# A change to a kernel

A Trainium2 kernel in raw Bass. Each change is traced through the code before it is run; then its result is given, and at the end why.

## The inputs

From the reference program:

~~~python
D_MODEL = 1024
BATCH = 1
SEQ = 512
DEPTH = 2
DEC_BATCH = 8
DEC_SEQ = 4
PAST_LEN = 4096
PAGE_SIZE = 128
MIX_WIDTH = D_MODEL
HG_HEADS = 4
HG_DK = MIX_WIDTH // 2 // HG_HEADS
HG_DV = HG_DK
RT_HEADS = 4
RT_DK = MIX_WIDTH // 2 // RT_HEADS
RT_DV = RT_DK
HG_W = HG_HEADS * HG_DK
RT_W = RT_HEADS * RT_DK
PROJ_COLS = 4 * HG_W + 4 * RT_W
SPLITS = [HG_W, 2 * HG_W, 3 * HG_W, 4 * HG_W, 4 * HG_W + RT_W, 4 * HG_W + 2 * RT_W, 4 * HG_W + 3 * RT_W]
N_META = 16
CHUNK = 64
CONV_W = 3
D_FF = 2816
ROPE_BASE = 10000.0
LN_EPS = 1e-5
F_EPS = 1e-6
ALPHA = (2 * DEPTH) ** 0.25
BETA = (8 * DEPTH) ** -0.25
kernel_name = 'hymba_hgrn2_retention_convffn_step'
_drawn_inputs = setup_inputs
def setup_inputs(seed: int = 0) -> dict:
    key = jax.random.key(seed)
    ks = jax.random.split(key, 24)
    f32 = jnp.float32
    def nrm(k, shape, s):
        return jax.random.normal(k, shape, f32) * s
    col_scale = jnp.concatenate([jnp.ones((2 * HG_W,), f32), jnp.full((HG_W,), BETA, f32), jnp.ones((HG_W,), f32),
                                 jnp.ones((2 * RT_W,), f32), jnp.full((RT_W,), BETA, f32), jnp.ones((RT_W,), f32)])
    return {
        'x_prompt': nrm(ks[0], (BATCH, SEQ, D_MODEL), 1.0),
        'x_sample': nrm(ks[1], (DEC_BATCH, DEC_SEQ, D_MODEL), 1.0),
        'state_hgrn': nrm(ks[2], (DEPTH, DEC_BATCH, HG_HEADS, HG_DK, HG_DV), 0.5),
        'state_ret': nrm(ks[3], (DEPTH, DEC_BATCH, RT_HEADS, RT_DK, RT_DV), 1.0),
        'state_conv': nrm(ks[4], (DEPTH, DEC_BATCH, CONV_W - 1, D_FF), 1.0),
        'meta_tokens': nrm(ks[5], (N_META, D_MODEL), 1.0),
        'emb_ln_g': 1.0 + nrm(ks[6], (D_MODEL,), 0.02),
        'emb_ln_b': nrm(ks[7], (D_MODEL,), 0.02),
        'lb_logits': nrm(ks[8], (DEPTH, HG_W), 0.5),
        'w_in': nrm(ks[9], (DEPTH, D_MODEL, PROJ_COLS), D_MODEL ** -0.5) * col_scale,
        'hg_norm_g': 1.0 + nrm(ks[10], (DEPTH, HG_W), 0.02),
        'rt_gn_g': 1.0 + nrm(ks[11], (DEPTH, RT_W), 0.02),
        'rt_gn_b': nrm(ks[12], (DEPTH, RT_W), 0.02),
        'w_o': nrm(ks[13], (DEPTH, MIX_WIDTH, D_MODEL), MIX_WIDTH ** -0.5 * BETA),
        'ln1_g': 1.0 + nrm(ks[14], (DEPTH, D_MODEL), 0.02),
        'ln1_b': nrm(ks[15], (DEPTH, D_MODEL), 0.02),
        'w_a': nrm(ks[16], (DEPTH, D_MODEL, D_FF), D_MODEL ** -0.5),
        'w_b': nrm(ks[17], (DEPTH, D_MODEL, D_FF), D_MODEL ** -0.5),
        'conv_w': nrm(ks[18], (DEPTH, CONV_W, D_FF), CONV_W ** -0.5),
        'conv_b': nrm(ks[19], (DEPTH, D_FF), 0.02),
        'w_down': nrm(ks[20], (DEPTH, D_FF, D_MODEL), D_FF ** -0.5 * BETA),
        'ln2_g': 1.0 + nrm(ks[21], (DEPTH, D_MODEL), 0.02),
        'ln2_b': nrm(ks[22], (DEPTH, D_MODEL), 0.02),
    }
def setup_inputs(seed=0):
    import zlib
    import numpy as np
    out = dict(_drawn_inputs(seed))
    spreads = {}
    factors = {'hg_norm_g': 8.0, 'rt_gn_g': 8.0, 'rt_gn_b': 8.0, 'conv_b': 8.0}
    for name, (base, spread) in spreads.items():
        noise = np.random.default_rng([zlib.crc32(name.encode()), seed]).standard_normal(out[name].shape)
        drawn = base * np.exp(spread * noise) if base else spread * noise
        out[name] = __import__('jax').numpy.asarray(drawn.astype(out[name].dtype))
    for name, factor in factors.items():
        out[name] = (out[name] * factor).astype(out[name].dtype)
    return out
~~~

## The kernel

This version passes the check below. Parts that the changes do not touch are left out, as marked.

~~~python
from contextlib import ExitStack
import concourse.bass as bass
import numpy as np
from concourse import mybir
F32 = mybir.dt.float32
F16 = mybir.dt.float16
ALU = mybir.AluOpType
ACT = mybir.ActivationFunctionType
P = 128
D_MODEL = 1024
DEPTH = 2
SEQ = 512
N_META = 16
# ... lines 14 to 22 left out
TP = N_META + SEQ
TS = DEC_BATCH * DEC_SEQ
T = TP + TS
HALF = T // 2
KT = D_MODEL // P
# ... lines 28 to 42 left out
TT5 = 5
R5 = T - 4 * P
TAIL = TP - 4 * P
# ... lines 46 to 53 left out
SCR_LN = (2, 1, 1)
# ... lines 55 to 59 left out
OT_LAYER = 2 + HEADS + 2 * HEADS
# ... lines 61 to 71 left out
def const_tables():
    cols, n = const_columns()
    tab = np.zeros((P, n), np.float32)
# ... lines 75 to 118 left out
class Scratch:
    def __init__(self, base, *done):
        self.full, self.bank = base[0], [base[1], base[2]]
        for d in done:
            self.full, self.bank = self.full + d[0], [self.bank[0] + d[1], self.bank[1] + d[2]]
    def job(self, bank):
        free = self.bank[bank]
        self.full, self.bank[bank] = self.full + 1, free + 1
        return self.full, free
def hybrid_decoder_step(nc, x_prompt, x_sample, state_hgrn, state_ret, state_conv, meta_tokens, emb_ln_g, emb_ln_b,
# ... lines 129 to 131 left out
    cols, n_const = const_columns()
# ... lines 133 to 148 left out
    with ExitStack() as ctx:
        def sb(name, shape, dt=F32):
            return ctx.enter_context(nc.sbuf_tensor(name, shape, dt))
        def sem(name):
            return ctx.enter_context(nc.semaphore(name))
        tab = sb("tab", [P, n_const])
        X = sb("X", [P, KT, T])
# ... lines 156 to 165 left out
        Fb, T1, T2, T3, B, Q, QS, QD, KE, E, V, G = (
# ... lines 167 to 174 left out
        PTR = part(RT_OFF[-1] + TAIL)
        SQ, R, TO = part(T), part(T), part(T)
        assert at[0] <= FT * T - D_FF
        CIN = shared[0:2 * DEC_BATCH, FT * T - D_FF:FT * T]
# ... lines 179 to 185 stand in the diff
        PTS = sb("PTS", [C, TP])
        PTSS = sb("PTSS", [TS, TS])
        RSB = sb("RSB", [P, P])
        KVS = sb("KVS", [P, TS])
# ... lines 190 to 197 left out
        CW2 = sb("CW2", [P, DEPTH * FT])
        LBT, OMLB = sb("LBT", [P, DEPTH * HEADS]), sb("OMLB", [P, DEPTH * HEADS])
        LE = sb("LE", [P, 6, HEADS])
# ... lines 201 to 206 stand in the diff
        decay_at, eps_at = cols["decay"][0], cols["eps"][0]
# ... lines 208 to 214 stand in the diff
        half_used = sem("half_used")
        acc_full = sem("acc_full")
        acc_read = [sem(f"acc_read{s}") for s in range(2)]
        scr_full = sem("scr_full")
        scr_read = [sem(f"scr_read{s}") for s in range(2)]
        ot_full, ot_read = sem("ot_full"), sem("ot_read")
# ... lines 221 to 227 stand in the diff
        ew_ready, v_ready, g_raw, g_clamped, g_sig, g_ready = (
            sem(n) for n in ("ew_ready", "v_ready", "g_raw", "g_clamped", "g_sig", "g_ready"))
        tok_ready, vx_ready, pts_ready, states_ready = sem("tok_ready"), sem("vx_ready"), sem("pts_ready"), sem("states_ready")
        decays_used = sem("decays_used")
        sn_decayed, e_ready = sem("sn_decayed"), sem("e_ready")
        sn_ready, s0_in, sn_stored, fin_stored, fin_ready = (
            sem("sn_ready"), sem("s0_in"), sem("sn_stored"), sem("fin_stored"), sem("fin_ready"))
        o_copied, oc_ready, hsq_ready, hr_ready = sem("o_copied"), sem("oc_ready"), sem("hsq_ready"), sem("hr_ready")
        to_ready, oh_ready, ol_ready = sem("to_ready"), sem("oh_ready"), sem("ol_ready")
        cin_in, cst_ready, a_ready, conv_ready, gelu_ready = (
# ... lines 238 to 244 stand in the diff
            return tuple(s + l * n for s, n in zip(SCR_START, SCR_LAYER))
        def scr_hg(l, p):
            return Scratch(base(l), SCR_LN, tuple(p * n for n in SCR_HG))
        def scr_rt(l, p):
            return Scratch(base(l), SCR_LN, tuple(HEADS * n for n in SCR_HG), tuple(p * n for n in SCR_RT))
        def scr_cin(l):
            return scr_rt(l, HEADS)
        def scr_ln1(l):
            return Scratch(tuple(scr_rt(l, HEADS).job(0)[:1]) + tuple(scr_rt(l, HEADS).bank), (0, 1, 0))
        def scr_cout(l):
            s = scr_ln1(l)
            return Scratch((s.full, *s.bank), SCR_LN)
        def bcast(ap, n):
            return ap.unsqueeze(2).to_broadcast([ap.shape[0], ap.shape[1], n])
        def level_halves(n, src=None):
            h, end = LEVELS[n], TP // (2 * LEVELS[n]) * 2 * LEVELS[n]
            v = (Z[:, n, 0:end] if src is None else src[:, 0:end]).rearrange("p (b t) -> p b t", t=2 * h)
            return v[:, :, 0:h], v[:, :, h:2 * h]
        block = ctx.enter_context(nc.Block())
        @block.sync
# ... lines 265 to 275 stand in the diff
                    sp.dma_start(dst, src).then_inc(stage_full[s], 16)
            def unit(s):
                return stage[:, s, :].rearrange("p (k c) -> p k c", k=KT)
            def load_sections(s, j, l, p, sections):
                load(s, j, [(unit(s)[:, :, P * n:P * n + P], w_in_v[:, ds(l * KT, KT), ds(p * P + sec * HEADS * P, P)])
                            for n, sec in enumerate(sections)])
            def load_columns(s, j, l, w, c):
                load(s, j, [(unit(s)[:, k:k + KT // 2, :], w[:, ds(l * KT + k, KT // 2), ds(c, 2 * P)])
                            for k in (0, KT // 2)])
# ... lines 285 to 288 left out
            sp.wait_ge(scr_full, 1)
            with sp.Fori(0, DEPTH) as l:
# ... lines 291 to 303 left out
                with sp.Fori(0, KT) as m:
# ... lines 305 to 307 left out
        def _(pool):
            for n, counter in enumerate((fin_stored, sn_stored, cso_stored)):
                pool.dma_start(unread[0:1, n:n + 1], consts[0:1, 0:1]).then_inc(counter, 16)
            nc.gpsimd.memset(PTS[:, :], 0.0).then_inc(pts_zero, 1)
            def move(ready, out, src, done):
# ... lines 313 to 323 stand in the diff
                move((ot_full, ot_done), S0b, s0_v[ds(l * SEQS + p, DEC_BATCH, HEADS)].rearrange("b k v -> k b v"), s0_in)
                pool.wait_ge(tok_ready, hh + 1)
                nc.gpsimd.tensor_tensor(VX[:, :, :], KVTS[:, 1:2, :].to_broadcast([TS, DEC_BATCH, P]), bcast(seqm[0:TS, :], P),
                                        ALU.mult).then_inc(vx_ready, 1)
                if kind == 0:
                    pool.wait_ge(s0_in, 16 * (hh + 1))
                    pool.wait_ge(sn_stored, 16 + 16 * hh)
                    nc.gpsimd.tensor_tensor(SNb, S0b, bcast(E[:, TP + DEC_SEQ - 1:T:DEC_SEQ], P), ALU.mult).then_inc(sn_decayed, 1)
# ... lines 332 to 347 stand in the diff
        @block.tensor
        def _(pe):
            mm = nc.tensor.matmul
            def transpose_params():
                pe.wait_ge(consts_in, 16)
                pe.wait_ge(params_in, 16 * N_PARAM_DMAS)
                for b, (at_, n) in enumerate(((0, ROWS01), (P, ROWS01), (2 * P, ROWS2))):
# ... lines 355 to 363 stand in the diff
                        pe.wait_ge(scr_read[bank], free)
                        for k in range(4):
# ... lines 366 to 377 stand in the diff
                    mm(SCR[:, h, 0:HALF], ones_ln, S2[:, h * HALF:(h + 1) * HALF], start=True, stop=True).then_inc(scr_full, 1)
            def products(acc, s, width, col, wk, xh, xl, xk, n, first, final, wait_k=None, between=()):
                for k in range(n):
# ... lines 381 to 391 left out
            def gemm_tile(l, j, s, c, half_tile, xh, xl, wait_k=None, between=()):
# ... lines 393 to 395 left out
                products(c, s, 2 * P, c * P, lambda k: k, xh, xl, 0, KT, True, True, wait_k, between).then_inc(acc_full, 1)
            def job(scr, bank):
                _, free = scr.job(bank)
                pe.wait_ge(scr_read[bank], free)
            def hg_steps(l, p, scr, slots):
# ... lines 401 to 407 left out
                def scores(n):
                    bank, first, second = HG_JOBS[n]
# ... lines 410 to 421 left out
                    last.then_inc(scr_full, 1)
                def transposes(n):
# ... lines 424 to 438 left out
                    last.then_inc(scr_full, 1)
                def state_steps(n):
# ... lines 441 to 447 left out
                    last.then_inc(scr_full, 1)
                def output(c):
                    if c == 0:
# ... lines 451 to 453 left out
                        pe.wait_ge(ot_read, 1 + l * OT_LAYER + 1 + p)
# ... lines 455 to 459 left out
                    if c == NC - 1:
                        sample_output(QD).then_inc(ot_full, 1)
                def mean_square(bank):
# ... lines 463 to 466 left out
                    mm(SCR[:, bank, 0:b - a], ones_h, SQ[:, a:b], start=True, stop=True).then_inc(scr_full, 1)
# ... lines 468 to 488 left out
            def rt_steps(l, p, scr):
                hh = l * 2 * HEADS + HEADS + p
                def transposes(bank, src):
# ... lines 492 to 497 left out
                    last.then_inc(scr_full, 1)
                def rest_transposes():
# ... lines 500 to 503 left out
                    last.then_inc(scr_full, 1)
                def scores(n):
# ... lines 506 to 512 left out
                    last.then_inc(scr_full, 1)
                def final_state():
# ... lines 515 to 519 left out
                    last.then_inc(scr_full, 1)
                def output(h):
                    if h == 0:
                        pe.wait_ge(pts_ready, hh + 1)
                        pe.wait_ge(s0_in, 16 * (hh + 1))
                        pe.wait_ge(ot_read, 1 + l * OT_LAYER + 1 + HEADS + 2 * p)
# ... lines 526 to 532 left out
                    if h == 1:
                        sample_output(QS).then_inc(ot_full, 1)
                def centre(bank):
# ... lines 536 to 539 left out
                    mm(SCR[:, bank, 0:b - a], center, SQ[:, a:b], start=True, stop=True).then_inc(scr_full, 1)
                def variance():
                    pe.wait_ge(hsq_ready, hh + 1)
                    pe.wait_ge(ot_read, 1 + l * OT_LAYER + 2 + HEADS + 2 * p)
                    mm(OT[:, 0, 0:SPLIT], ones_h, SQ[:, 0:SPLIT], start=True, stop=True)
                    mm(OT[:, 1, 0:REST], ones_h, SQ[:, SPLIT:T], start=True, stop=True).then_inc(ot_full, 1)
# ... lines 546 to 560 left out
            def conv_states(l):
# ... lines 562 to 565 left out
                last.then_inc(scr_full, 1)
            def output_projection(l, steps):
# ... lines 568 to 574 left out
                for slot, step in steps:
                    if slot // 2 >= 2 * (KT - 1):
                        step()
                conv_states(l)
                for c in range(2):
                    products(c, 0, 2 * P, c * P, lambda k: KT - 1, OH, OL, KT - 1, 1, False, True,
                             (ol_ready, (l + 1) * 2 * HEADS)).then_inc(acc_full, 1)
                for n in range(2, 8):
# ... lines 583 to 590 stand in the diff
                group(l, HEADS, hg_steps(l, HEADS - 1, scr_hg(l, HEADS - 1), HG_SLOTS_RT))
                with pe.Fori(0, HEADS - 1) as p:
                    group(l, p + HEADS + 1, rt_steps(l, p, scr_rt(l, p)))
                output_projection(l, rt_steps(l, HEADS - 1, scr_rt(l, HEADS - 1)))
                norm_stats(2 * l + 1, l * OT_LAYER + OT_LAYER - 1, scr_ln1(l))
# ... lines 596 to 601 left out
                for q in range(6):
                    bank = 1 - q % 2
                    _, free = scr.job(bank)
                    pe.wait_ge(scr_read[bank], free)
                    for f in range(4 * q, min(4 * q + 4, FT)):
                        last = nc.tensor.transpose(SCR[0:18, bank, (f - 4 * q) * P:(f - 4 * q + 1) * P], CSB[:, f, :], ident)
                    last.then_inc(scr_full, 1)
                with pe.Fori(0, KT // 2) as q:
                    for c in range(2):
                        j = l * SLOT_UNITS + 21 + 2 * q + c
                        pe.wait_ge(acc_read[c], 1 + l * ACC_TILES + D_TILE // 2 + q)
                        for s in range(2):
                            pe.wait_ge(w_lo[s], 1 + j + 1)
# ... lines 615 to 621 stand in the diff
                n = P if i < 4 else R5
                for q in range(2):
                    _, free = scr.job(q)
                    pe.wait_ge(scr_read[q], free)
                    for k in range(4):
                        last = nc.tensor.transpose(SCR[0:n, q, k * P:(k + 1) * P], X[:, 4 * q + k, i * P:i * P + n], ident)
                    last.then_inc(scr_full, 1)
# ... lines 629 to 635 stand in the diff
                loads.append((rows[CONV_W * FT:ROWS01, l, :], conv_b[l].rearrange("(f p) -> f p", p=P)))
            norms = [(emb_ln_g, emb_ln_b)] + [pr for l in range(DEPTH) for pr in ((ln1_g[l], ln1_b[l]), (ln2_g[l], ln2_b[l]))]
            for n, pr in enumerate(norms):
                for h, src in enumerate(pr):
                    loads.append((rows[16 * n + 8 * h:16 * n + 8 * h + 8, 2, :], src.rearrange("(k p) -> k p", p=P)))
            for at_, src in ((ROW_HG, hg_norm_g), (ROW_RG, rt_gn_g), (ROW_RB, rt_gn_b), (ROW_LB, lb_logits)):
                loads.append((rows[at_:at_ + 8, 2, :], src.rearrange("l (h p) -> (l h) p", p=P)))
# ... lines 643 to 648 stand in the diff
                f(WH[:, s, 0:width], stage[:, s, 0:width], ACT.Copy, scale=W_SCALE).then_inc(w_hi[s], 1)
            def squares(n, m, y):
                act.wait_ge(y_ready, y)
                act.wait_ge(sq_used, 1 + n * KT + m)
                src = X[:, m, :] if isinstance(m, int) else X[:, ds(m, 1), :].rearrange("p o t -> p (o t)")
                f(SQT[:, 0:T], src, ACT.Square).then_inc(sq_ready, 1)
# ... lines 655 to 669 stand in the diff
                    f(X[:, m, :], X[:, m, :], ACT.Identity, scale=g, bias=b).then_inc(ln_out, 1)
            def sigmoid(buf, width, done):
                f(buf[:, 0:width], buf[:, 0:width], ACT.Exp, scale=-1.0)
                act.drain()
# ... lines 674 to 676 left out
            def read_acc(buf, c, tile, done):
                act.wait_ge(acc_full, 1 + tile + 1)
                f(halves(buf[:, 0:T]), ACC[:, c, :, 0:HALF], ACT.Copy, scale=INV_W).then_inc(acc_read[c], 1)
                if done is not None:
                    act.drain().then_inc(done, 1)
            def hg_gate(l, p):
# ... lines 683 to 687 left out
                f(T3[:, 0:T], T1[:, 0:T], ACT.Ln, bias=1.0, scale=LBT[:, ds(n, 1)]).then_inc(lnf_parts, 1)
# ... lines 689 to 691 left out
                f(Fb[:, 0:T], Fb[:, 0:T], ACT.Copy, scale=OMLB[:, ds(n, 1)]).then_inc(k_ready, 1)
# ... lines 693 to 701 left out
            def hg_query(l, p):
# ... lines 703 to 706 left out
                f(E[:, 0:T], B[:, 0:T], ACT.Exp).then_inc(e_ready, 1)
# ... lines 708 to 710 left out
            def hg_a(l, p, scr):
                for bank, dst in ((1, KTOK), (0, VTOK)):
                    full, _ = scr.job(bank)
                    act.wait_ge(scr_full, full)
                    f(dst[0:C, 0:4 * P], SCR[0:C, bank, :], ACT.Copy).then_inc(scr_read[bank], 1)
                full, _ = scr.job(1)
                act.wait_ge(scr_full, full)
# ... lines 718 to 721 left out
                last.then_inc(scr_read[1], 1)
                full, _ = scr.job(0)
                act.wait_ge(scr_full, full)
                f(KVTS[:, :, :], SCR[0:TS, 0, 0:2 * P].rearrange("p (n v) -> p n v", n=2), ACT.Copy).then_inc(scr_read[0], 1)
                act.drain().then_inc(tok_ready, 1)
            def hg_c(l, p):
                act.wait_ge(ot_full, l * OT_LAYER + 2 + p)
                f(SQ[:, 0:SPLIT], OT[:, 0, 0:SPLIT], ACT.Square)
                f(SQ[:, SPLIT:T], OT[:, 1, 0:REST], ACT.Square).then_inc(hsq_ready, 1)
            def high_output(row, hh):
                act.wait_ge(to_ready, hh + 1)
                f(OH[:, ds(row, 1), :].rearrange("p o t -> p (o t)"), TO[:, :], ACT.Copy).then_inc(oh_ready, 1)
            eps_h = tab[:, eps_at + 5:eps_at + 6]
            def hg_d(l, p, scr):
                hh = l * 2 * HEADS + p
                act.wait_ge(g_ready, hh + 1)
                for bank, (a, b) in enumerate(((0, SPLIT), (SPLIT, T))):
                    full, _ = scr.job(bank)
                    act.wait_ge(scr_full, full)
                    f(R[:, a:b], SCR[:, bank, 0:b - a], ACT.Ln, bias=eps_h).then_inc(scr_read[bank], 1)
# ... lines 742 to 753 left out
            def rt_a(l, p, scr):
                k_at = cols["k_dec"][0]
                full, _ = scr.job(0)
                act.wait_ge(scr_full, full)
# ... lines 758 to 760 left out
                full, _ = scr.job(1)
                act.wait_ge(scr_full, full)
                f(VTOK[:, 0:4 * P], SCR[:, 1, :], ACT.Copy).then_inc(scr_read[1], 1)
                full, _ = scr.job(0)
# ... lines 765 to 772 left out
            def rt_b(l, p, scr):
                hh = l * 2 * HEADS + HEADS + p
                full, _ = scr.job(0)
# ... lines 776 to 829 left out
            act.wait_ge(scr_full, 1)
            for b, n in ((0, ROWS01), (1, ROWS01), (2, ROWS2)):
                last = f(par[:, b * P:b * P + n], SCR[:, 0, b * P:b * P + n], ACT.Copy)
            last.then_inc(scr_read[0], 1)
# ... lines 834 to 839 left out
            with act.Fori(0, DEPTH) as l:
# ... lines 841 to 854 left out
                full, _ = scr_cin(l).job(0)
                act.wait_ge(scr_full, full)
                f(CST[:, :, :], SCR[:, 0, 0:FT * 16].rearrange("p (f b) -> p f b", f=FT), ACT.Copy).then_inc(scr_read[0], 1)
# ... lines 858 to 868 left out
                with act.Fori(0, FT // 2) as i:
# ... lines 870 to 882 left out
                    for c in range(2):
                        act.wait_ge(ht_ready, n0 + c + 1)
                        f(HH[:, ds(2 * i + c, 1), :].rearrange("p o t -> p (o t)"), CX[c][:, 0:T], ACT.Copy).then_inc(hh_ready, 1)
                scr = scr_cout(l)
                for q in range(6):
                    bank = 1 - q % 2
                    full, _ = scr.job(bank)
                    w = (min(4 * q + 4, FT) - 4 * q) * P
                    act.wait_ge(scr_full, full)
                    f(CSO[:, 4 * q * P:4 * q * P + w], SCR[0:18, bank, 0:w], ACT.Copy).then_inc(scr_read[bank], 1)
                act.drain().then_inc(cso_ready, 1)
                def down(q, last):
                    for c in range(2):
                        split_hi(1, l * SLOT_UNITS + 21 + 2 * q + c, (acc_full, 1 + l * TILES + D_TILE + 2 * q + c), UNIT_D)
                        if not (last and c == 1):
                            split_hi(0, l * SLOT_UNITS + 22 + 2 * q + c, (half_used, l * KT + 2 * q + c + 1), UNIT_D)
                        squares(2 * l + 2, 2 * q + c, 2 + (2 * l + 1) * KT + 2 * q + c)
                with act.Fori(0, KT // 2 - 1) as q:
                    down(q, False)
                down(KT // 2 - 1, True)
            nc.scalar.preload_act_table_set("natural_log_exp_and_others")
            norm_apply(2 * DEPTH, DEPTH * OT_LAYER, last=True)
# ... lines 905 to 917 stand in the diff
                elif i < 4:
                    act.dma_start(yp[i * P - N_META:(i + 1) * P - N_META, :], XT[:, i, :]).then_inc(out_stored, 16)
                else:
                    act.dma_start(yp[4 * P - N_META:SEQ, :], XT[0:TAIL, 4, :]).then_inc(out_stored, 16)
                    act.dma_start(y_sample.rearrange("b t d -> (b t) d"), XT[TAIL:R5, 4, :]).then_inc(out_stored, 16)
            act.wait_ge(out_stored, 16 * 6)
        @block.vector
        def _(dve):
            tt, ts, stt = nc.vector.tensor_tensor, nc.vector.tensor_scalar, nc.vector.scalar_tensor_tensor
            def split_lo(s, j, width=UNIT):
                dve.wait_ge(w_hi[s], j + 1)
                stt(out=WL[:, s, 0:width], in0=stage[:, s, 0:width], scalar=W_SCALE, in1=WH[:, s, 0:width],
                    op0=ALU.mult, op1=ALU.subtract).then_inc(w_lo[s], 1)
            def row(m):
                return X[:, m, :] if isinstance(m, int) else X[:, ds(m, 1), :].rearrange("p o t -> p (o t)")
            def zero_sums():
                nc.vector.memset(S1[:, 0:T], 0.0)
# ... lines 935 to 941 stand in the diff
            def residual(l, n, m, c, tile):
                dve.wait_ge(acc_full, 1 + l * TILES + tile + 1)
                stt(out=halves(row(m)), in0=ACC[:, c, :, 0:HALF], scalar=INV_W / ALPHA, in1=halves(row(m)),
                    op0=ALU.mult, op1=ALU.add).then_inc(acc_read[c], 1)
                dve.drain().then_inc(y_ready, 1)
# ... lines 947 to 953 stand in the diff
                    tt(VAR[:, h * HALF:(h + 1) * HALF], SCR[:, h, 0:HALF], MSQ[:, h * HALF:(h + 1) * HALF],
                       ALU.subtract).then_inc(scr_read[h], 1)
# ... lines 956 to 964 stand in the diff
                        tt(XL[:, m - 2, :], X[:, m - 2, :], XH[:, m - 2, :], ALU.subtract).then_inc(x_ready, 1)
            def hg_gate(l, p, tile):
                n = l * HEADS + p
                dve.wait_ge(acc_full, 1 + tile + 1)
                ts(halves(Fb[:, 0:T]), ACC[:, 0, :, 0:HALF], INV_W, CLAMP, ALU.mult, ALU.max).then_inc(acc_read[0], 1)
                dve.drain().then_inc(f_ready, 1)
                dve.wait_ge(lnf_parts, n + 1)
                tt(Fb[:, 0:T], Fb[:, 0:T], T2[:, 0:T], ALU.add).then_inc(f2_ready, 1)
# ... lines 973 to 978 left out
            def hg_exponents(l, p):
# ... lines 980 to 988 left out
                tt(DK[:, :].rearrange("p (b t) -> p b t", t=A), B[:, 0:TP].rearrange("p (b t) -> p b t", t=A),
                   bcast(B[:, AT:TP:A], A), ALU.subtract).then_inc(diff_ready, 1)
            def hg_query(l, p, j, mixed, steps):
                n = l * HEADS + p
                dve.wait_ge(acc_read[1], 1 + l * ACC_TILES + 2 * p + 1)
                ts(T1[:, 0:T], Q[:, 0:T], CLAMP, None, ALU.max).then_inc(q_clamped, 1)
# ... lines 995 to 998 left out
                for m in range(len(LEVELS)):
                    left, _ = level_halves(m)
# ... lines 1001 to 1005 left out
                for m in range(len(LEVELS)):
                    _, right = level_halves(m)
# ... lines 1008 to 1013 left out
                if mixed is not None:
                    dve.wait_ge(ot_full, mixed)
                tt(QD[:, 0:T], Q[:, 0:T], E[:, 0:T], ALU.mult)
                dve.drain().then_inc(ew_ready, 1)
            def rotate(c, dst):
                tt(halves(T1[0:64, 0:T]), ACC[64:P, c, :, 0:HALF], halves(sinT[64:P, :]), ALU.mult)
                tt(halves(T1[64:P, 0:T]), ACC[0:64, c, :, 0:HALF], halves(sinT[0:64, :]), ALU.mult)
                tt(halves(T2[:, 0:T]), ACC[:, c, :, 0:HALF], halves(cosT), ALU.mult).then_inc(acc_read[c], 1)
# ... lines 1022 to 1026 left out
            def rt_query(l, p, j, tile, mixed):
                dve.wait_ge(acc_full, 1 + tile + 1)
                split_lo(0, j)
                if mixed is not None:
                    dve.wait_ge(ot_full, mixed)
# ... lines 1032 to 1038 left out
            def out_gate(hh):
                dve.wait_ge(g_sig, hh + 1)
                tt(G[:, 0:T], G[:, 0:T], R[:, :], ALU.mult).then_inc(g_ready, 1)
# ... lines 1042 to 1047 left out
            def add_sample_steps(scr, banks):
                for n, bank in enumerate(banks):
                    full, _ = scr.job(bank)
                    dve.wait_ge(scr_full, full)
                    w = SN[:, 512 * n:512 * (n + 1)]
                    tt(w, w, SCR[:, bank, :], ALU.add).then_inc(scr_read[bank], 1)
                dve.drain().then_inc(sn_ready, 1)
            def hg_scores(l, p, scr):
# ... lines 1056 to 1066 left out
                for n, (bank, first, second) in enumerate(HG_JOBS):
                    full, _ = scr.job(bank)
# ... lines 1069 to 1083 left out
            def hg_states(l, p, scr):
                hh = l * 2 * HEADS + p
                dve.wait_ge(fin_stored, 16 + 16 * hh)
                for n in range(2):
                    full, _ = scr.job(1 - n)
# ... lines 1089 to 1128 left out
            def rt_a(l, p, scr):
                hh = l * 2 * HEADS + HEADS + p
                bank = 1
                for job in RT_JOBS:
                    full, _ = scr.job(bank)
# ... lines 1134 to 1149 left out
            def rt_c(l, p, scr):
                for bank, (a, b) in ((1, (0, SPLIT)), (0, (SPLIT, T))):
                    full, _ = scr.job(bank)
                    dve.wait_ge(scr_full, full)
                    nc.vector.tensor_copy(TO[:, a:b], SCR[:, bank, 0:b - a]).then_inc(scr_read[bank], 1)
                dve.drain().then_inc(oc_ready, 1)
            def rt_d(l, p):
# ... lines 1157 to 1163 left out
                tt(TO[:, :], TO[:, :], G[:, 0:T], ALU.mult).then_inc(to_ready, 1)
# ... lines 1165 to 1228 left out
            scr = Scratch((1, 1, 0))
            for i in range(TT5):
                n = P if i < 4 else R5
                for q in range(2):
                    full, _ = scr.job(1 - q)
                    dve.wait_ge(scr_full, full)
                    nc.vector.tensor_copy(X[:, 4 * q:4 * q + 4, i * P:i * P + n],
# ... lines 1236 to 1241 stand in the diff
            with dve.Fori(0, DEPTH) as l:
                ot0 = l * OT_LAYER
                split_lo(0, l * SLOT_UNITS)
                norm_apply(2 * l, Scratch(base(l)))
# ... lines 1246 to 1267 left out
                with dve.Fori(0, FT // 2) as i:
# ... lines 1269 to 1287 left out
                    for c in range(2):
# ... lines 1289 to 1291 left out
                        stt(out=halves(cx[:, 0:T]), in0=ACC[:, c, :, 0:HALF], scalar=INV_W, in1=halves(cx[:, 0:T]),
                            op0=ALU.mult, op1=ALU.mult).then_inc(acc_read[c], 1)
                        dve.drain().then_inc(ht_ready, 1)
                    for c in range(2):
                        one = lambda t: t[:, ds(2 * i + c, 1), :].rearrange("p o t -> p (o t)")
                        dve.wait_ge(hh_ready, n0 + c + 1)
                        tt(one(HL), CX[c][:, 0:T], one(HH), ALU.subtract).then_inc(h_ready, 1)
# ... lines 1299 to 1303 left out
                            split_lo(0, l * SLOT_UNITS + 22 + 2 * q + c, UNIT_D)
                        residual(l, 2 * l + 2, 2 * q + c, c, D_TILE + 2 * q + c)
                with dve.Fori(0, KT // 2 - 1) as q:
# ... lines 1307 to 1312 stand in the diff
HG_SLOTS = ([1, 2, 3, 4, 5, 6, 7], [7, 8, 9, 10], [12, 13], [22, 22], [23, 23, 24, 24, 25, 25], [28, 28])
HG_SLOTS_RT = ([1, 2, 3, 4, 5, 6, 7], [8, 9, 10, 11], [12, 13], [14, 15], [19, 20, 21, 22, 23, 23], [27, 28])
REST_HG = TP - SPLIT
LEFT, RIGHT = CHUNKS[:3], CHUNKS[3:]
HG_JOBS = [(0, (1, RIGHT), (0, None)), (1, (1, LEFT), None), (0, (2, LEFT), None), (1, (2, RIGHT), (3, RIGHT)),
           (0, (3, LEFT), None), (1, (4, LEFT), None), (0, (4, RIGHT), None)]
RT_SLOTS = ([3, 4, 5], [6, 7, 8, 9, 10], [11], [12, 13], [15, 16], [21, 22], [28])
_INS = ['x_prompt', 'x_sample', 'state_hgrn', 'state_ret', 'state_conv', 'meta_tokens', 'emb_ln_g', 'emb_ln_b',
# ... lines 1321 to 1342 left out
~~~

## The check

Each version is built for the chip and then run in the instruction-level simulator with its race detector on. The run must end, and the outputs must be finite and agree with the reference within bounds. A version can fail by a data race, a semaphore race, a deadlock, NaN or inf, wrong values, a read of memory that it has not written, or a refusal by the build. The simulator fills memory that was never written with NaN and refuses most reads of bytes that still belong to an earlier tile. The race detector takes semaphore waits and drains, with what follows from them, as order. Queue order serves between TensorE's matmuls and transposes, except in the row-tile case below; on another engine it does not order a compute instruction's write after an earlier compute instruction's read, whatever the distance. It also counts as data races, when nothing orders them, two engines on one PSUM bank and 32-partition quadrant, reads included; two matmuls from different row tiles of one tiling mode into one bank and quadrant; and two Pool instructions in which different Q7 cores both read or both write the same 16 partitions, the cores being counted from each operand's start partition. A wait on an engine's compute instruction covers its earlier compute instructions. Most reads of SBUF or PSUM bytes last written under another tensor's name are refused, padding included.

## Change 1, to the kernel above

~~~diff
--- before.py
+++ after.py
@@ -179,7 +179,7 @@
         CSO = OHL[:, :, :].rearrange("p k t -> p (k t)").bitcast(F32)[0:2 + 2 * DEC_BATCH, 0:D_FF]
         XT = shared[:, 0:TT5 * D_MODEL].rearrange("p (i d) -> p i d", i=TT5)
         S0b, SNb = (t.rearrange("p (b v) -> p b v", b=DEC_BATCH) for t in (S0, SN))
-        S1, S2, SQT, MU, MSQ, VAR, RSTD, MR = B, Q, E, T1, T2, T3, QS, QD
+        S1, S2, SQT, MU, MSQ, VAR, RSTD = B, Q, E, T1, T2, T3, QS
         AX, CX = (T1, T2), (T3, Fb)
         VX = sb("VX", [TS, DEC_BATCH, P])
         KVTS = sb("KVTS", [TS, 2, P])
@@ -201,6 +201,7 @@
         def table(name):
             a, w = cols[name]
             return tab[:, a:a + w]
+        first_tables = cols["cos"][0]
         ident, ones_ln, ones_h, center = (table(n) for n in ("ident", "ones_ln", "ones_h", "center"))
         cosT, sinT, keep, mask32, seqm = (table(n) for n in ("cos", "sin", "keep", "mask32", "seq"))
         masks = table("masks").rearrange("p (n t) -> p n t", t=C)
@@ -208,7 +209,8 @@
         ACC = ctx.enter_context(nc.psum_tensor("ACC", [P, 2, 2, 512], F32))
         OT = ctx.enter_context(nc.psum_tensor("OT", [P, 2, 512], F32))
         SCR = ctx.enter_context(nc.psum_tensor("SCR", [P, 2, 512], F32))
-        consts_in, params_in, x_in = sem("consts_in"), sem("params_in"), sem("x_in")
+        consts_in, tables_in, params_in = sem("consts_in"), sem("tables_in"), sem("params_in")
+        x_in = [sem(f"x_in{i}") for i in range(3)]
         stage_full = [sem(f"stage_full{s}") for s in range(2)]
         w_hi = [sem(f"w_hi{s}") for s in range(2)]
         w_lo = [sem(f"w_lo{s}") for s in range(2)]
@@ -221,7 +223,7 @@
         params_ready, lb_max, lb_exp = sem("params_ready"), sem("lb_max"), sem("lb_exp")
         pts_zero = sem("pts_zero")
         y_ready, sq_ready, sq_used, sums_ready = sem("y_ready"), sem("sq_ready"), sem("sq_used"), sem("sums_ready")
-        mu_ready, var_ready, rstd_ready, mr_ready = sem("mu_ready"), sem("var_ready"), sem("rstd_ready"), sem("mr_ready")
+        mu_ready, msq_ready, var_ready, rstd_ready = sem("mu_ready"), sem("msq_ready"), sem("var_ready"), sem("rstd_ready")
         ln_mul, ln_sub, ln_out, x_ready = sem("ln_mul"), sem("ln_sub"), sem("ln_out"), sem("x_ready")
         f_ready, lnf_parts, f2_ready, k_ready = sem("f_ready"), sem("lnf_parts"), sem("f2_ready"), sem("k_ready")
         q_clamped, q_sig, diff_ready, exps_ready = sem("q_clamped"), sem("q_sig"), sem("diff_ready"), sem("exps_ready")
@@ -238,7 +240,7 @@
             sem("cin_in"), sem("cst_ready"), sem("a_ready"), sem("conv_ready"), sem("gelu_ready"))
         ht_ready, hh_ready, h_ready, cso_ready, cso_stored = (
             sem("ht_ready"), sem("hh_ready"), sem("h_ready"), sem("cso_ready"), sem("cso_stored"))
-        out_ready, out_stored = sem("out_ready"), sem("out_stored")
+        out_ready, out_right, out_stored = sem("out_ready"), sem("out_right"), sem("out_stored")
         def halves(ap):
             return ap.rearrange("p (a n) -> p a n", a=2)
         def base(l):
@@ -265,11 +267,11 @@
         def _(sp):
             xp = x_prompt.rearrange("b t d -> (b t) d")
             first = P - N_META
-            sp.dma_start(XT[0:N_META, 0, :], meta_tokens).then_inc(x_in, 16)
-            sp.dma_start(XT[N_META:P, 0, :], xp[0:first, :]).then_inc(x_in, 16)
-            sp.dma_start(XT[:, 1:4, :], xp[first:first + 3 * P, :].rearrange("(i p) d -> p i d", p=P)).then_inc(x_in, 16)
-            sp.dma_start(XT[0:TAIL, 4, :], xp[first + 3 * P:SEQ, :]).then_inc(x_in, 16)
-            sp.dma_start(XT[TAIL:R5, 4, :], x_sample.rearrange("b t d -> (b t) d")).then_inc(x_in, 16)
+            sp.dma_start(XT[0:N_META, 0, :], meta_tokens).then_inc(x_in[0], 16)
+            sp.dma_start(XT[N_META:P, 0, :], xp[0:first, :]).then_inc(x_in[0], 16)
+            sp.dma_start(XT[:, 1:4, :], xp[first:first + 3 * P, :].rearrange("(i p) d -> p i d", p=P)).then_inc(x_in[1], 16)
+            sp.dma_start(XT[0:TAIL, 4, :], xp[first + 3 * P:SEQ, :]).then_inc(x_in[2], 16)
+            sp.dma_start(XT[TAIL:R5, 4, :], x_sample.rearrange("b t d -> (b t) d")).then_inc(x_in[2], 16)
             def load(s, j, halves_):
                 sp.wait_ge(w_lo[s], 1 + j)
                 for dst, src in halves_:
@@ -313,11 +315,10 @@
                 pool.wait_ge(params_ready, 1)
                 pool.wait_ge(*ready)
                 pool.dma_start(out, src).then_inc(done, 16)
-            def norm_middle(n):
-                pool.wait_ge(mr_ready, n + 1)
+            def norm_centre(n):
+                pool.wait_ge(mu_ready, n + 1)
                 for m in range(KT):
-                    pool.wait_ge(ln_mul, n * KT + m + 1)
-                    nc.gpsimd.tensor_tensor(X[:, m, :], X[:, m, :], MR[:, 0:T], ALU.subtract).then_inc(ln_sub, 1)
+                    nc.gpsimd.tensor_tensor(X[:, m, :], X[:, m, :], MU[:, 0:T], ALU.subtract).then_inc(ln_sub, 1)
             def head_states(l, p, kind, s0_v, sn_v, fin_v, fin_src):
                 hh = l * 2 * HEADS + kind * HEADS + p
                 ot_done = l * OT_LAYER + 1 + (p if kind == 0 else HEADS + 2 * p)
@@ -332,16 +333,16 @@
                 move((fin_ready, hh + 1), fin_v[ds((l * HEADS + p) * P, P), :], fin_src, fin_stored)
                 move((sn_ready, hh + 1), sn_v[ds(l * SEQS + p, DEC_BATCH, HEADS)].rearrange("b k v -> k b v"), SNb, sn_stored)
             with pool.Fori(0, DEPTH) as l:
-                norm_middle(2 * l)
+                norm_centre(2 * l)
                 move((acc_full, 1 + l * TILES), CIN, cin_v[ds(l * 2 * DEC_BATCH, 2 * DEC_BATCH), :], cin_in)
                 with pool.Fori(0, HEADS) as p:
                     head_states(l, p, 0, s0_hg_v, sn_hg_v, fin_hg_v, SC[:, (NC - 1) * P:NC * P])
                 with pool.Fori(0, HEADS) as p:
                     head_states(l, p, 1, s0_rt_v, sn_rt_v, fin_rt_v, RSB[:, :])
-                norm_middle(2 * l + 1)
+                norm_centre(2 * l + 1)
                 move((cso_ready, l + 1), cp_v[ds(l * 2, 2), :], CSO[0:2, :], cso_stored)
                 move((cso_ready, l + 1), cs_v[ds(l * 2 * DEC_BATCH, 2 * DEC_BATCH), :], CSO[2:18, :], cso_stored)
-            norm_middle(2 * DEPTH)
+            norm_centre(2 * DEPTH)
             pool.wait_ge(fin_stored, 16 + 16 * DEPTH * 2 * HEADS)
             pool.wait_ge(sn_stored, 16 + 16 * DEPTH * 2 * HEADS)
             pool.wait_ge(cso_stored, 16 + 32 * DEPTH)
@@ -355,9 +356,10 @@
                     last = nc.tensor.transpose(SCR[:, 0, at_:at_ + n], rows[0:n, b, :], ident[0:n, 0:n])
                 last.then_inc(scr_full, 1)
             def transpose_x(scr):
-                pe.wait_ge(x_in, 5 * 16)
                 for i in range(TT5):
                     n = P if i < 4 else R5
+                    if i in (0, 1, 4):
+                        pe.wait_ge(x_in[(i + 2) // 3], (32, 16, 32)[(i + 2) // 3])
                     for q in range(2):
                         bank = 1 - q
                         _, free = scr.job(bank)
@@ -366,12 +368,19 @@
                             last = nc.tensor.transpose(SCR[:, bank, k * P:k * P + n],
                                                        XT[0:n, i, (4 * q + k) * P:(4 * q + k + 1) * P], ident[0:n, 0:n])
                         last.then_inc(scr_full, 1)
-            def norm_stats(n, ot, scr):
+            def norm_means():
+                pe.wait_ge(y_ready, 1)
+                for h in range(2):
+                    for m in range(KT):
+                        last = mm(OT[:, h, 0:HALF], ones_ln, X[:, m, h * HALF:(h + 1) * HALF], start=(m == 0), stop=(m == KT - 1))
+                last.then_inc(ot_full, 1)
+            def norm_stats(n, ot, scr, means=True):
                 pe.wait_ge(sums_ready, n + 1)
-                pe.wait_ge(ot_read, 1 + ot)
-                for h in range(2):
-                    last = mm(OT[:, h, 0:HALF], ones_ln, S1[:, h * HALF:(h + 1) * HALF], start=True, stop=True)
-                last.then_inc(ot_full, 1)
+                if means:
+                    pe.wait_ge(ot_read, 1 + ot)
+                    for h in range(2):
+                        last = mm(OT[:, h, 0:HALF], ones_ln, S1[:, h * HALF:(h + 1) * HALF], start=True, stop=True)
+                    last.then_inc(ot_full, 1)
                 for h in range(2):
                     _, free = scr.job(h)
                     pe.wait_ge(scr_read[h], free)
@@ -583,8 +592,9 @@
                     gemm_tile(l, j + n // 4, n // 2 % 2, n % 2, O_TILE // 2 + n // 2, OH, OL)
             transpose_params()
             transpose_x(Scratch((1, 1, 0)))
+            norm_means()
+            norm_stats(0, 0, Scratch(base(0)), means=False)
             with pe.Fori(0, DEPTH) as l:
-                norm_stats(2 * l, l * OT_LAYER, Scratch(base(l)))
                 group(l, 0)
                 with pe.Fori(0, HEADS - 1) as p:
                     group(l, p + 1, hg_steps(l, p, scr_hg(l, p), HG_SLOTS))
@@ -615,7 +625,7 @@
                             products(c, s, P, 0, lambda k: k, HH, HL, s * KD, KD, s == 0, s == 1,
                                      (h_ready, 1 + l * FT + s * KD + 1) if c == 0 else None
                                      ).then_inc(acc_full if s == 1 else half_used, 1)
-            norm_stats(2 * DEPTH, DEPTH * OT_LAYER, Scratch(base(DEPTH)))
+                norm_stats(2 * l + 2, (l + 1) * OT_LAYER, Scratch(base(l + 1)))
             scr = Scratch(base(DEPTH), SCR_LN)
             pe.wait_ge(ln_out, (2 * DEPTH + 1) * KT)
             for i in range(TT5):
@@ -629,7 +639,7 @@
         @block.scalar
         def _(act):
             f = nc.scalar.activation
-            act.dma_start(tab[:, :], consts).then_inc(consts_in, 16)
+            act.dma_start(tab[:, 0:first_tables], consts[:, 0:first_tables]).then_inc(consts_in, 16)
             loads = []
             for l in range(DEPTH):
                 loads.append((rows[0:CONV_W * FT, l, :], conv_w[l].rearrange("j (f p) -> (j f) p", p=P)))
@@ -643,6 +653,7 @@
             assert len(loads) == N_PARAM_DMAS
             for dst, src in loads:
                 act.dma_start(dst, src).then_inc(params_in, 16)
+            act.dma_start(tab[:, first_tables:n_const], consts[:, first_tables:n_const]).then_inc(tables_in, 16)
             def split_hi(s, j, used, width=UNIT):
                 act.wait_ge(*used)
                 act.wait_ge(stage_full[s], 32 * (j + 1))
@@ -655,15 +666,15 @@
             def norm_apply(n, ot, last=False):
                 act.wait_ge(ot_full, ot + 1)
                 src = OT[:, :, 0:HALF]
-                f(halves(MU[:, 0:T]), src, ACT.Copy)
+                f(halves(MU[:, 0:T]), src, ACT.Copy).then_inc(mu_ready, 1)
                 f(halves(MSQ[:, 0:T]), src, ACT.Square).then_inc(ot_read, 1)
-                act.drain().then_inc(mu_ready, 1)
+                act.drain().then_inc(msq_ready, 1)
                 act.wait_ge(var_ready, n + 1)
                 f(RSTD[:, 0:T], VAR[:, 0:T], ACT.Ln, bias=tab[:, ds(eps_at + n, 1)])
                 act.drain()
                 f(RSTD[:, 0:T], RSTD[:, 0:T], ACT.Exp, scale=-0.5).then_inc(rstd_ready, 1)
                 for m in range(KT):
-                    act.wait_ge(ln_sub, n * KT + m + 1)
+                    act.wait_ge(ln_mul, n * KT + m + 1)
                     g, b = (par[:, ds(n * 16 + 2 * P + m + 8 * h, 1)] for h in range(2))
                     if not last:
                         f(XH[:, m, :], X[:, m, :], ACT.Identity, scale=g, bias=b)
@@ -905,13 +916,13 @@
             scr = Scratch(base(DEPTH), SCR_LN)
             for i in range(TT5):
                 n = P if i < 4 else R5
-                for q in range(2):
-                    full, _ = scr.job(q)
-                    act.wait_ge(scr_full, full)
-                    last = f(XT[0:n, i, q * 512:(q + 1) * 512], SCR[0:n, q, :], ACT.Copy)
-                    last.then_inc(scr_read[q], 1)
+                full, _ = scr.job(0)
+                scr.job(1)
+                act.wait_ge(scr_full, full)
+                f(XT[0:n, i, 0:512], SCR[0:n, 0, :], ACT.Copy).then_inc(scr_read[0], 1)
                 act.drain().then_inc(out_ready, 1)
                 act.wait_ge(out_ready, i + 1)
+                act.wait_ge(out_right, i + 1)
                 yp = y_prompt.rearrange("b t d -> (b t) d")
                 if i == 0:
                     act.dma_start(yp[0:P - N_META, :], XT[N_META:P, 0, :]).then_inc(out_stored, 16)
@@ -935,7 +946,8 @@
                 nc.vector.memset(S2[:, 0:T], 0.0)
                 dve.drain()
             def add_sums(n, m):
-                tt(S1[:, 0:T], S1[:, 0:T], row(m), ALU.add)
+                if not isinstance(n, int):
+                    tt(S1[:, 0:T], S1[:, 0:T], row(m), ALU.add)
                 dve.wait_ge(sq_ready, n * KT + m + 1)
                 tt(S2[:, 0:T], S2[:, 0:T], SQT[:, 0:T], ALU.add).then_inc(sq_used, 1)
                 dve.drain()
@@ -947,7 +959,7 @@
                 add_sums(n, m)
             def norm_apply(n, scr, last=False):
                 dve.drain().then_inc(sums_ready, 1)
-                dve.wait_ge(mu_ready, n + 1)
+                dve.wait_ge(msq_ready, n + 1)
                 for h in range(2):
                     full, _ = scr.job(h)
                     dve.wait_ge(scr_full, full)
@@ -956,9 +968,9 @@
                 dve.drain()
                 ts(VAR[:, 0:T], VAR[:, 0:T], 0.0, None, ALU.max).then_inc(var_ready, 1)
                 dve.wait_ge(rstd_ready, n + 1)
-                tt(MR[:, 0:T], MU[:, 0:T], RSTD[:, 0:T], ALU.mult).then_inc(mr_ready, 1)
                 for m in range(KT + 2):
                     if m < KT:
+                        dve.wait_ge(ln_sub, n * KT + m + 1)
                         tt(X[:, m, :], X[:, m, :], RSTD[:, 0:T], ALU.mult).then_inc(ln_mul, 1)
                     if m >= 2 and not last:
                         dve.wait_ge(ln_out, n * KT + m - 1)
@@ -1236,6 +1248,7 @@
                                           SCR[:, 1 - q, :].rearrange("p (k t) -> p k t", k=4)[:, :, 0:n]).then_inc(scr_read[1 - q], 1)
             dve.drain().then_inc(y_ready, 1)
             dve.wait_ge(pts_zero, 1)
+            dve.wait_ge(tables_in, 16)
             zero_sums()
             with dve.Fori(0, KT) as m:
                 add_sums(0, m)
@@ -1307,6 +1320,14 @@
                     down(q, False)
                 down(KT // 2 - 1, True)
             norm_apply(2 * DEPTH, Scratch(base(DEPTH)), last=True)
+            scr = Scratch(base(DEPTH), SCR_LN)
+            for i in range(TT5):
+                n = P if i < 4 else R5
+                scr.job(0)
+                full, _ = scr.job(1)
+                dve.wait_ge(scr_full, full)
+                nc.vector.tensor_copy(XT[0:n, i, 512:1024], SCR[0:n, 1, :]).then_inc(scr_read[1], 1)
+                dve.drain().then_inc(out_right, 1)
 N_PARAM_DMAS = 2 * DEPTH + 2 * (2 * DEPTH + 1) + 4
 RT_JOBS = [[(0, 0, SPLIT, 0)], [(0, SPLIT, TP, 0)], [(1, P, TP, 0)],
            [(2, 2 * P, TP, 0), (3, 3 * P, TP, TP - 2 * P)], [(4, 4 * P, TP, 0)]]
~~~

### Trace

1. The hunks in order:
   - `MR` (alias of `QD`) is dropped.
   - `first_tables = cols["cos"][0]` is added.
   - `tables_in` is new, and `x_in` becomes three semaphores.
   - `mr_ready` goes and `msq_ready` comes. `out_right` is new.
   - SP: the five x loads are spread over `x_in[0..2]`.
   - Pool: `norm_centre` subtracts `MU` from `X` before the scaling.
   - PE: `transpose_x` waits at tiles 0, 1 and 4, `norm_means` (OT, both banks) is new, `norm_stats` gains `means`, its call for norm 0 moves before the layer loop, and its calls for norms 2 and 4 stand at the end of the loop.
   - ACT: the table load is split, `mu_ready` sits on the Copy, `msq_ready` on the drain, the apply loop waits `ln_mul`, and the output copy takes SCR bank 0 only.
   - DVE: `add_sums` skips S1 for an int `n`, `norm_apply` waits `msq_ready` and then `ln_sub`, a `tables_in` wait is added, and the output copy takes SCR bank 1.

2. x loads. `x_in[0]` gets two DMAs (32), `x_in[1]` one (16), `x_in[2]` two (32). The waits are: i=0 gives index 2//3=0, value 32; i=1 gives 3//3=1, value 16; i=4 gives 6//3=2, value 32. Tiles 2 and 3 come from the `XT[:, 1:4, :]` DMA waited at i=1. Each wait is for the full total of the DMAs on its semaphore. Closed.

3. Tables. Could an engine read columns from `first_tables` up before they land? PE needs `ident` for the transposes and `ones_ln` for `norm_means`; both are behind `consts_in` only if they precede `cos`. The column order is in left-out lines, though `first_tables` is named for that split. DVE waits `tables_in` 16 before `zero_sums`. ACT reads `eps` after `var_ready` n+1, which DVE gives after that wait. Pool reads `seqm` after `tok_ready`, which follows norm 0. PE reads `ones_h` and `center` in head steps, after norm 0. What the DVE prelude in lines 1165 to 1228 reads is not printed. All printed readers are ordered, given that column order.

4. `norm_means`. It waits `y_ready` 1, given by the DVE drain after all `X` copies. T = 528+32 = 560 and HALF = 280, so one matmul writes 280 fp32 columns in one bank. For h=0, m runs 0 to 7 with start at m=0 and stop at m=7; then h=1 does the same in the other bank. The `first_mm` matmul clears its own bank only, so the groups do not disturb each other. The sum over m with `ones_ln` equals `ones_ln` on the summed `S1`. `ot_full` becomes 1, and ACT at norm 0 waits `ot + 1`, consistent with the old count.
   The old `ot_read` >= 1 wait is gone for norm 0. Was OT in use? No printed code touches OT earlier. The seed of `ot_read` is not printed, but every later wait is 1 plus the number of reads, so it needs the seed and the readers' increments together. No wait is met by a different set.

5. `norm_stats` for norm 0. It waits `sums_ready` 1, skips OT, and does S2 into SCR from `Scratch(base(0))`, the same base as before. At the end of layer 0 the call is n=2, ot=OT_LAYER, base(1), the old call at the head of l=1. At the end of layer 1 it is n=4, 2*OT_LAYER, base(2), the old tail call. PE issue order and all counts are unchanged. Closed.

6. `add_sums`. Norm 0 calls `add_sums(0, m)` with n int, so S1 is not accumulated, and nobody reads S1 there. In `residual`, n is `2 * l + 2` with `l` a Fori value, and by the same form `2 * l + 1` for the other norm; neither is a Python int, so S1 is summed. S2 keeps its drain after each add, so the next add reads finished data.

7. Pool writes `X` earlier now. Can it overwrite `X` under a reader? `pool.wait_ge(mu_ready, n + 1)` is met by ACT's Copy.
   - Norm 0: PE's reads of `X` end before `ot_full` 1, which ACT waited. ACT's squares of `X` precede the Copy on ACT, and a wait on ACT's instruction covers its earlier ones. DVE reads no `X` in the sums; its copies into `X` are behind `y_ready`.
   - Norms 1 to 4: ACT's wait on `ot_full` follows PE's `sums_ready` n+1, a DVE drain after every residual and S1 add. The squares are consumed via `sq_ready` before that.
   `mu_ready` on the Copy itself fires at completion, so `MU` is written when Pool reads it. Both Pool operands start at partition 0 in SBUF, so each core stays on its own partitions. This closes.

8. The chain for tile m. Pool gives `ln_sub` n*8+m+1; DVE waits it, scales by RSTD after `rstd_ready`, and gives `ln_mul`; ACT waits `ln_mul` n*8+m+1, then writes; DVE waits `ln_out` n*8+m-1 for tile m-2. At m=2 that is n*8+1, ACT's first tile. Does a cycle arise? Pool waits only on `mu_ready`, and ACT on DVE tile m issued before. At m=9 the wait is n*8+8, also reachable. The algebra (x-mu)*r equals x*r-mu*r. No cycle.

9. MSQ and MU. DVE waits `msq_ready`, on an ACT drain after the Square, then reads MSQ; it no longer reads MU. Later ACT or DVE writes of T1 follow Pool's read through `ln_sub`, `ln_mul` and `ln_out`. `MR` has no remaining user, so QD simply goes unused here. At norm 0 ACT writes T1, possibly overlapping XT; PE's XT reads precede `ot_full`. Closed.

10. Output stage. PE does bank q=0 then 1 for each i. ACT's `full` for i=0 is base+1, and DVE's, after `scr.job(0)`, is base+2; at i=2 they are base+5 and base+6; at i=4, base+9 and base+10. `scr_read[0]` comes from ACT and `scr_read[1]` from DVE, one per tile, as PE's `free` counts. PSUM banks differ, so ACT on bank 0 and DVE on bank 1 do not collide, and PE returns to a bank only after its read.

11. Does DVE's new write of XT race older accesses to those bytes? XT is in `shared`, which also holds working buffers. DVE waits `scr_full`; PE got there after `ln_out` (2*DEPTH+1)*KT = 40. That covers ACT's apply work, DVE's last RSTD read through `ln_mul`, Pool's MU reads through `ln_sub`, and PE's down-projection reads. DVE's own earlier reads are thus ordered by semaphore, not queue order. Older store DMAs faced the same bytes being written by conv before this point; those lines are partly left out, and the chain from ACT reaches DVE through PE.

12. Output DMA. ACT waits `out_ready` i+1 and `out_right` i+1, the latter on a DVE drain after the copy of columns 512:1024. Both halves are written for `0:n`; at i=4 n=48, and rows 0:16 and 16:48 are stored. The tile copies never write a region already being stored.

13. Weighing. No ordering hole, count mismatch or illegal operand is found. The residual risk is the unprinted column order and table reads in the DVE prelude. The riskiest new access is Pool's in-place subtract on `X`, closed by `pool.wait_ge(mu_ready, n + 1)` behind ACT's squares and PE's `ot_full`. The forecast is that the version passes.

Verdict before the run: it passes the check (chance of passing: 87 in 100).

### Result

The version passed the check.

## Why change 1 passed

A near version failed with a semaphore race:

~~~text
SemaphoreRace: Activation (I-3254) increments semaphore 100:consts_in from 16 to 32 and is not ordered after PE (I-498)'s wait for it >= 16, which can be met by Activation (I-3235) (incremented it to 16) and also by this update: on hardware the wait may pass after either.
~~~

From that version to this one:

~~~diff
--- before.py
+++ after.py
@@ -210,5 +210,5 @@
         OT = ctx.enter_context(nc.psum_tensor("OT", [P, 2, 512], F32))
         SCR = ctx.enter_context(nc.psum_tensor("SCR", [P, 2, 512], F32))
-        consts_in, params_in = sem("consts_in"), sem("params_in")
+        consts_in, tables_in, params_in = sem("consts_in"), sem("tables_in"), sem("params_in")
         x_in = [sem(f"x_in{i}") for i in range(3)]
         stage_full = [sem(f"stage_full{s}") for s in range(2)]
@@ -241,5 +241,5 @@
         ht_ready, hh_ready, h_ready, cso_ready, cso_stored = (
             sem("ht_ready"), sem("hh_ready"), sem("h_ready"), sem("cso_ready"), sem("cso_stored"))
-        out_ready, out_stored = sem("out_ready"), sem("out_stored")
+        out_ready, out_right, out_stored = sem("out_ready"), sem("out_right"), sem("out_stored")
         def halves(ap):
             return ap.rearrange("p (a n) -> p a n", a=2)
@@ -654,5 +654,5 @@
             for dst, src in loads:
                 act.dma_start(dst, src).then_inc(params_in, 16)
-            act.dma_start(tab[:, first_tables:n_const], consts[:, first_tables:n_const]).then_inc(consts_in, 16)
+            act.dma_start(tab[:, first_tables:n_const], consts[:, first_tables:n_const]).then_inc(tables_in, 16)
             def split_hi(s, j, used, width=UNIT):
                 act.wait_ge(*used)
@@ -922,5 +922,6 @@
                 f(XT[0:n, i, 0:512], SCR[0:n, 0, :], ACT.Copy).then_inc(scr_read[0], 1)
                 act.drain().then_inc(out_ready, 1)
-                act.wait_ge(out_ready, 2 * i + 2)
+                act.wait_ge(out_ready, i + 1)
+                act.wait_ge(out_right, i + 1)
                 yp = y_prompt.rearrange("b t d -> (b t) d")
                 if i == 0:
@@ -1248,5 +1249,5 @@
             dve.drain().then_inc(y_ready, 1)
             dve.wait_ge(pts_zero, 1)
-            dve.wait_ge(consts_in, 32)
+            dve.wait_ge(tables_in, 16)
             zero_sums()
             with dve.Fori(0, KT) as m:
@@ -1327,5 +1328,5 @@
                 dve.wait_ge(scr_full, full)
                 nc.vector.tensor_copy(XT[0:n, i, 512:1024], SCR[0:n, 1, :]).then_inc(scr_read[1], 1)
-                dve.drain().then_inc(out_ready, 1)
+                dve.drain().then_inc(out_right, 1)
 N_PARAM_DMAS = 2 * DEPTH + 2 * (2 * DEPTH + 1) + 4
 RT_JOBS = [[(0, 0, SPLIT, 0)], [(0, SPLIT, TP, 0)], [(1, P, TP, 0)],
~~~

The fragile place is the split of the `consts` load. ACT now issues two DMAs into `tab`: columns `0:first_tables` first, and the rest after all the parameter loads. PE waits for the first with `pe.wait_ge(consts_in, 16)` before it transposes.

In the near version the second DMA also incremented `consts_in`, and DVE waited for 32. The message says that Activation's I-3254 raises `consts_in` from 16 to 32 and is not ordered after PE's I-498 wait for at least 16, so either DMA can meet that wait. I-498 is likely the printed wait in `transpose_params`. The message decides the case: a wait that can also be met by an increment ordered neither after the wait nor after the increments it counted is a race.

The Trainium skill's DMA page gives the physical ground. Engine completions of two DMAs in flight on one semaphore can fill a count before the first transfer has fully landed. PE could then read an incomplete `ident`.

Here the second DMA ends in `.then_inc(tables_in, 16)` and DVE waits with `dve.wait_ge(tables_in, 16)`. The printed code then gives `consts_in` one increment of 16, so its 16 means exactly the first transfer. The three `x_in` semaphores hold to the same rule, since their waits of 32, 16 and 32 are full totals. The simulator pass does not settle the chip.

The trace in hindsight. The forecast was right. Step 2 applied the deciding rule to `x_in`, where each wait equals the full total. Step 3 never applied it to `consts_in`: it asked only whether readers come after the tables land, not whether the second DMA could meet PE's wait of 16. So the place where the near version failed was passed over, although its closing line was listed in step 1.

Steps 3, 4 and 11 rested partly on left-out lines: the column order and the DVE prelude, the seed of `ot_read`, and the older users of the `XT` bytes. The pass settles these for the simulator. The Pool subtract on `X`, called the riskiest, was soundly closed in step 7.

To carry over. When one DMA is split in two so that a consumer can start on the first part, check that the second part increments a semaphore of its own, that every wait on a shared one asks for the full total, or that the second part's increment is ordered after the wait for the first or after the first part's increment.
